# A change to a kernel

A Trainium2 kernel in Tile for eight cores. Each change is traced through the code before it is run; then its result is given, and at the end why.

## The inputs

From the reference program:

~~~python
D_MODEL = 2048
BATCH = 1
SEQ = 512
DEPTH = 1
N_META = 16
BLOCK_Q = 128
SB_HEADS = 8
SB_HEAD_DIM = 128
SB_WIDTH = SB_HEADS * SB_HEAD_DIM
DIFF_HEADS = 8
DIFF_QK_DIM = 64
DIFF_V_DIM = 2 * DIFF_QK_DIM
DIFF_QK_WIDTH = DIFF_HEADS * 2 * DIFF_QK_DIM
DIFF_WIDTH = DIFF_HEADS * DIFF_V_DIM
MIX_WIDTH = SB_WIDTH + DIFF_WIDTH
IN_SIZES = (SB_WIDTH, SB_WIDTH, SB_WIDTH, SB_WIDTH,
            DIFF_QK_WIDTH, DIFF_QK_WIDTH, DIFF_WIDTH, DIFF_WIDTH)
IN_WIDTH = 4 * SB_WIDTH + 2 * DIFF_QK_WIDTH + 2 * DIFF_WIDTH
ROPE_THETA = 500000.0
ROT_DIM = DIFF_QK_DIM // 4
RMS_EPS = 1e-6
SUBLN_EPS = 1e-5
kernel_name = "hybrid_stickbreak_diffattn_layer"
_drawn_inputs = setup_float32
def setup_float32(seed: int = 0) -> dict:
    key = jax.random.key(0)
    ks = jax.random.split(key, 13)
    f32 = jnp.float32
    x = jax.random.normal(ks[0], (BATCH, SEQ, D_MODEL), f32)
    meta = jax.random.normal(ks[1], (N_META, D_MODEL), f32)
    norm_w = 1.0 + 0.02 * jax.random.normal(ks[2], (DEPTH, D_MODEL), f32)
    w_in = jax.random.normal(ks[3], (DEPTH, D_MODEL, IN_WIDTH), f32) * D_MODEL ** -0.5
    q_norm_w = 1.0 + 0.02 * jax.random.normal(ks[4], (DEPTH, DIFF_QK_DIM), f32)
    k_norm_w = 1.0 + 0.02 * jax.random.normal(ks[5], (DEPTH, DIFF_QK_DIM), f32)
    lambda_q1 = 0.1 * jax.random.normal(ks[6], (DEPTH, DIFF_QK_DIM), f32)
    lambda_k1 = 0.1 * jax.random.normal(ks[7], (DEPTH, DIFF_QK_DIM), f32)
    lambda_q2 = 0.1 * jax.random.normal(ks[8], (DEPTH, DIFF_QK_DIM), f32)
    lambda_k2 = 0.1 * jax.random.normal(ks[9], (DEPTH, DIFF_QK_DIM), f32)
    subln_w = 1.0 + 0.02 * jax.random.normal(ks[10], (DEPTH, DIFF_V_DIM), f32)
    w_out = jax.random.normal(ks[11], (DEPTH, MIX_WIDTH, D_MODEL), f32) * MIX_WIDTH ** -0.5
    return {"x": x, "meta": meta, "norm_w": norm_w, "w_in": w_in,
            "q_norm_w": q_norm_w, "k_norm_w": k_norm_w,
            "lambda_q1": lambda_q1, "lambda_k1": lambda_k1,
            "lambda_q2": lambda_q2, "lambda_k2": lambda_k2,
            "subln_w": subln_w, "w_out": w_out}
def setup_float32(seed=0):
    import zlib
    import numpy as np
    out = dict(_drawn_inputs(seed))
    spreads = {}
    factors = {'norm_w': 3.761,
     'q_norm_w': 8.0,
     'k_norm_w': 8.0,
     'lambda_q1': 6.971,
     'lambda_k2': 8.0,
     'subln_w': 22.897}
    for name, (base, spread) in spreads.items():
        noise = np.random.default_rng([zlib.crc32(name.encode()), seed]).standard_normal(out[name].shape)
        drawn = base * np.exp(spread * noise) if base else spread * noise
        out[name] = __import__('jax').numpy.asarray(drawn.astype(out[name].dtype))
    for name, factor in factors.items():
        out[name] = (out[name] * factor).astype(out[name].dtype)
    return out
def setup_inputs():
    return {k: jnp.asarray(v).astype(jnp.bfloat16) for k, v in setup_float32(0).items()}
~~~

## The kernel

This version passes the check below.

~~~python
import math
from contextlib import ExitStack
import ml_dtypes
import numpy as np
from concourse import mybir
import concourse.bass as bass
from concourse.libnrt import PhysicalAddress, logical_to_physical_core_id, get_dma_mask_from_physical
AF = mybir.ActivationFunctionType
ALU = mybir.AluOpType
AX = mybir.AxisListType
BF = mybir.dt.bfloat16
FH = mybir.dt.float16
F32 = mybir.dt.float32
ORDER = """
D00 D01 C0 S00 S10 S20 S30 RB RB RB D10 KD DE0 D11 KD DE3 KD KS KS S21 DE1 DQ0 S01 S31 DQ0 DE2 DQ1 KD DW0 DW1 DQ0 S11 V20 SE2 DW3 SE3 DQ3 DQ3 SE1 SE0 DQ1 DW2 V10 DQ2 DQ3 DQ4 DQ1 V21 SS2 C1 KV DW4 DQ2 DQ2 SS2 DF0 VE2 C1 SS3 V00 TD0 SS3 SS1 DF3 DQ4 SS3 DF2 TD0 DF1 DQ4 TD3 SS2 V11 TD3 TD1 KV TD1 DF4 SS0 G20 SS2 SS3 SS0 SS1 TD2 Kd Kd TD2 V01 SD31 SD31 VE1 SD31 C1 G21 SS2 SS0 G30 SS3 GE2 SS0 SS1 SD30 KV VE0 SD30 G31 SS1 V30 KV SD30 W3 SD11 SD20 GE3 SD11 T30 V31 SD11 SS1 SD20 GE2 SD20 T30 SD21 GE3 VE3 T20 SD21 SD10 T31 G10 SD21 T20 T10 SD01 T31 PV3 SD10 SD10 W2 W1 T21 PV3 T21 SD01 G11 PV3 PV3 SD01 T10 SS0 T11 PV3 GE1 PV3 GE1 T11 SD00 SD00 SD00 PV2 PV3 PV3 T00 W0 PV1 PV2 PV3 PV2 G00 PV2 PV2 PV1 PV1 T00 PV1 PV1 T01 PV2 T01 PV1 G01 GE0 PV2 PV0 PV1 PV2 GE0 PV1 O30 PV2 PV0 PV0 O31 PV0 PV0 PV1 PV0 PV0 O31 O20 O21 PV0 O10 O11 O21 PV0 Y0 O00 O11 O01 O01 Y1
"""
def input_shard_spec():
    eight = ("core_a", "core_b", "hbm")
    return {"w_out": (None, None, eight), "x": (None, None, eight), "meta": (None, eight), "norm_w": (None, eight)}
def _consts():
    pos = np.arange(528, dtype=np.float64)
    inv = 500000.0 ** (-np.arange(0, 16, 2, dtype=np.float64) / 16)
    ang = pos[:, None] * inv[None, :]
    c, s = np.cos(ang), np.sin(ang)
    row = np.concatenate([c, c, -s, s], axis=1)
    tab = np.zeros((128, 5, 32), np.float32)
    for b in range(4):
        tab[:, b] = row[16 + 128 * b:16 + 128 * (b + 1)]
    tab[112:, 4] = row[:16]
    ident = np.eye(128, dtype=np.float32)
    q = np.arange(128)[:, None]
    k = np.arange(128)[None, :]
    m_sb = np.where(k < q, 0.0, 1.0).astype(np.float32)
    m_df = np.where(k <= q, 0.0, -1e30).astype(np.float32)
    cst = np.concatenate([ident, m_sb, m_df], axis=1)
    return tab.reshape(128, 160), cst.astype(ml_dtypes.bfloat16)
def kernel(tc, ins, outs):
    nc = tc.nc
    x, meta, w, wo, out = ins["x"], ins["meta"], ins["w_in"], ins["w_out"], outs[0]
    tab_np, cst_np = _consts()
    tab_d = nc.inline_tensor(tab_np)
    cst_d = nc.inline_tensor(cst_np)
    lam_init = 0.8 - 0.6 * math.exp(0.0)
    SEGS = [(4, 5), (0, 1), (2, 6), (3, 7)]
    with tc.sbuf_pool(name="sbuf", bufs=1) as pool, tc.sbuf_pool(name="work", bufs=2) as wk, \
            tc.psum_pool(name="pst", bufs=2) as pst, tc.psum_pool(name="psa", bufs=3) as psa, \
            tc.psum_pool(name="pss", bufs=1) as pss, tc.psum_pool(name="psm", bufs=1) as psm:
        pid = nc.sync.partition_id()
        xs = pool.tile([128, 4, 256], BF, name="xs")
        wt = pool.tile([128, 16, 8, 128], BF, name="wt")
        mt = pool.tile([128, 256], BF, name="mt")
        idt = pool.tile([128, 128], BF, name="idt")
        ident = idt[:]
        mk = pool.tile([128, 2, 528], BF, name="mk")
        idh = pool.tile([128, 128], FH, name="idh")
        tab = pool.tile([128, 5, 2, 16], F32, name="tab")
        nwb = pool.tile([128, 2], BF, name="nwb")
        wq = pool.tile([128, 2, 64], BF, name="wq")
        lv = pool.tile([128, 4, 64], BF, name="lv")
        sub = pool.tile([128, 1], BF, name="sub")
        subc = pool.tile([128, 1], F32, name="subc")
        Ss = [pool.tile([128, 17 + 128 * (b + 1)], F32, name=f"S{b}") for b in range(4)]
        wot = pool.tile([128, 16, 256], BF, name="wot")
        xv = x[0].rearrange("(b p) d -> p b d", p=128)
        wv = w[0].rearrange("(k p) (s c) -> p k s c", p=128, s=8)
        nc.scalar.dma_start(out=xs[:], in_=xv)
        nc.scalar.dma_start(out=ident, in_=cst_d[:, 0:128])
        nc.scalar.dma_start(out=nwb[:], in_=ins["norm_w"][0].rearrange("(j p) -> p j", p=128))
        nc.vector.memset(mt[:], 0.0)
        nc.scalar.dma_start(out=mt[112:128, :], in_=meta[:, :])
        def load_w(p, j):
            for g in SEGS[p]:
                nc.sync.dma_start(out=wt[:, j::2, g, :], in_=wv[:, j::2, g, bass.ds(pid * 128, 128)])
        def hold_w(p, j):
            for g in SEGS[p]:
                nc.gpsimd.memset(wt[0:1, j, g, 0:1], 0.0)
        mhalf = pool.tile([128, 8], F32, name="mhalf")
        half = pool.tile([128, 1], F32, name="half")
        nwT = pool.tile([128, 2], F32, name="nwT")
        xTm = pool.tile([128, 8, 32], FH, name="xTm")
        xm = [[pool.tile([128, 256], FH, name=f"xm{j}{h}") for h in range(2)] for j in range(2)]
        xmm = pool.tile([128, 2, 16], FH, name="xmm")
        xTp = [[pool.tile([128, 8, 256], FH, name=f"xTp{j}{h}") for h in range(2)] for j in range(2)]
        ssp = pool.tile([128, 5], F32, name="ssp")
        ssa = pool.tile([128, 8, 5], F32, name="ssa")
        mraw = pool.tile([128, 128], FH, name="mraw")
        mrawv = pool.tile([128, 2, 128], FH, name="mrawv")
        rrh = pool.tile([128, 5], FH, name="rrh")
        rrB = pool.tile([128, 512], F32, name="rrB")
        rrM = pool.tile([128, 16], F32, name="rrM")
        aws = [pool.tile([128, 240 + 128 * b + 16], BF, name=f"aw{b}") for b in range(4)]
        wws = [pool.tile([128, 240 + 128 * b + 16], BF, name=f"ww{b}") for b in range(4)]
        PARTS = {b: ((1, 2, 3, 4, 5, 6), (7,)) if b else ((1, 2), (3, 4, 5, 6), (7,)) for b in (3, 2, 1, 0)}
        yall = {b: [pool.tile([128, len(p), 256], BF, name=f"yall{b}{p[0]}") for p in PARTS[b]] for b in PARTS}
        ysem = {bp: 4 + i for i, bp in enumerate((b, p) for b in PARTS for p in PARTS[b])}
        qkB = [pool.tile([128, 2, 128], FH, name=f"qkB{b}") for b in range(5)]
        sbT = [[pool.tile([128, 256], FH, name=f"sbT{s}{h}") for h in range(2)] for s in range(2)]
        sbM = pool.tile([128, 16], FH, name="sbM")
        qkD = [pool.tile([128, 3, 128], FH, name=f"qkD{b}") for b in range(5)]
        raw = [pool.tile([128, 256], FH, name=f"raw{b}") for b in range(5)]
        rw = [pool.tile([128, 256], FH, name=f"rw{b}") for b in range(5)]
        wqk = pool.tile([128, 4, 64], BF, name="wqk")
        m4 = pool.tile([128, 8], F32, name="m4")
        m4e = pool.tile([128, 8], F32, name="m4e")
        vv = [pool.tile([128, 2, 128], BF, name=f"vv{b}") for b in range(5)]
        gss = [pool.tile([128, 4], F32, name=f"gss{b}") for b in range(5)]
        gse = [pool.tile([128, 4], F32, name=f"gse{b}") for b in range(5)]
        rst = [pool.tile([128, 4], F32, name=f"rst{b}") for b in range(5)]
        rr = pool.tile([128, 8], F32, name="rr")
        ms = pool.tile([128, 8], F32, name="ms")
        sst = pool.tile([128, 5], F32, name="sst")
        hr = pool.tile([128, 4], F32, name="hr")
        ls = pool.tile([128, 2], F32, name="ls")
        le = pool.tile([128, 2], F32, name="le")
        nlam = pool.tile([128, 1], F32, name="nlam")
        mps = psm.tile([128, 3, 16], F32, name="mps")
        acc1 = [psa.tile([128, 2, 256], F32, name="acc") for _ in range(2)]
        def wseg(k, p):
            a, b = SEGS[p]
            return wt[:, k, a:b + 1:(b - a), :]
        def xk(k, b):
            return xTp[k % 2][b // 2][:, k // 2, (b % 2) * 128:(b % 2 + 1) * 128]
        def xmk(k):
            return xTm[:, k // 2, (k % 2) * 16:(k % 2 + 1) * 16]
        ET = mybir.EngineType
        load_w(0, 0)
        order = ExitStack()
        order.enter_context(tc.manual_schedule(engines={ET.PE, ET.Activation, ET.DVE, ET.Pool, ET.SP}))
        warm = pool.tile([128, 512], BF, name="warm")
        nc.gpsimd.memset(warm[:], 0.0)
        wps = psa.tile([128, 512], F32, name="acc")
        def heat(n):
            for _ in range(n):
                nc.tensor.matmul(wps[:], warm[:, 0:128], warm[:], start=True, stop=True, skip_group_check=True)
        with tc.collective(replica_groups=[list(range(8))],
                           shared_outs=[t[:] for tt in xTp for t in tt] + [xTm[:], ssa[:]], sems=6) as cc:
            xsem = cc.sems
            def gather(i, dst, src):
                cc.remote_dma_broadcast_einops(dst, src, remote_sem=xsem[i], repeat="R p f -> S p R f")
                cc.wait_inc(xsem[i], 16, acquire=[dst])
            nc.scalar.preload_act_table_set("exp_and_others")
            nc.vector.tensor_copy(nwT[:], nwb[:])
            heat(4)
            for j in range(2):
                for h in range(2):
                    tp = pst.tile([128, 256], BF, name="tp")
                    for b in range(2):
                        nc.tensor.transpose(tp[:, b * 128:(b + 1) * 128], xs[:, 2 * h + b, j * 128:(j + 1) * 128], ident)
                    nc.vector.tensor_scalar_mul(xm[j][h][:], tp[:], nwT[:, j:j + 1])
            gather(0, xTp[0][0][:], xm[0][0][:])
            gather(1, xTp[0][1][:], xm[0][1][:])
            for b in range(4):
                jk = wk.tile([128, 256], BF, name="junka")
                nc.scalar.activation(jk[:], xs[:, b, :], AF.Square, accum_out=ssp[:, b:b + 1])
            jk = wk.tile([128, 256], BF, name="junka")
            nc.scalar.activation(jk[:], mt[:], AF.Square, accum_out=ssp[:, 4:5])
            tp = pst.tile([128, 2, 128], BF, name="tp")
            for j in range(2):
                nc.tensor.transpose(tp[:, j, :], mt[:, j * 128:(j + 1) * 128], ident)
            nc.vector.tensor_mul(xmm[:], tp[:, :, 112:128], nwT[:].unsqueeze(2).broadcast_to([128, 2, 16]))
            hold_w(1, 0)
            hold_w(0, 1)
            for tl in (mraw, mrawv):
                nc.gpsimd.memset(tl[:], 0.0)
            for b in range(4):
                nc.gpsimd.memset(qkD[b][0:64, 0, :], 0.0)
                nc.gpsimd.memset(qkD[b][64:128, 2, :], 0.0)
            nc.gpsimd.memset(mk[:, :, 0:400], 0.0)
            for tl in aws + wws:
                nc.gpsimd.memset(tl[:, 0:112], 0.0)
            for b in range(4):
                nc.gpsimd.memset(Ss[b][:, 16 + 128 * (b + 1):17 + 128 * (b + 1)], 1.0)
            gather(4, ssa[:], ssp[:])
            gather(5, xTm[:], xmm[:].rearrange("p j t -> p (j t)"))
            gather(2, xTp[1][0][:], xm[1][0][:])
            gather(3, xTp[1][1][:], xm[1][1][:])
            hold_w(1, 1)
            load_w(1, 0)
            load_w(0, 1)
            nc.sync.dma_start(out=wq[:, 0, :], in_=ins["q_norm_w"][0].partition_broadcast(128))
            nc.sync.dma_start(out=wq[:, 1, :], in_=ins["k_norm_w"][0].partition_broadcast(128))
            nc.sync.dma_start(out=tab[:].rearrange("p a b c -> p (a b c)"), in_=tab_d[:, :])
            load_w(1, 1)
            nc.sync.dma_start(out=mk[:, :, 400:528], in_=cst_d[:, 128:384].rearrange("p (s c) -> p s c", s=2))
            load_w(2, 0)
            for i, n in enumerate(["lambda_q1", "lambda_k1", "lambda_q2", "lambda_k2"]):
                nc.sync.dma_start(out=lv[:, i, :], in_=ins[n][0].partition_broadcast(128))
            nc.sync.dma_start(out=sub[:], in_=ins["subln_w"].rearrange("o p -> p o"))
            load_w(2, 1)
            load_w(3, 0)
            load_w(3, 1)
            nc.sync.dma_start(out=wot[:], in_=wo[0].rearrange("(t p) c -> p t c", p=128))
            for t_, v_ in ((mhalf, -0.5), (half, 0.5), (ms, 1.0)):
                nc.vector.memset(t_[:], v_)
            nc.vector.tensor_copy(idh[:], ident)
            nc.vector.tensor_reduce(sst[:], ssa[:].rearrange("p r c -> p c r"), AX.X, ALU.add)
            nc.vector.tensor_scalar(ms[:, 0:5], sst[:], 1.0 / 2048, 1e-6, ALU.mult, ALU.add)
            nc.gpsimd.tensor_tensor(rr[:, 0:5], ms[:, 0:5], mhalf[:, 0:5], ALU.pow)
            nc.vector.tensor_scalar_mul(m4[:], ms[:], 4.0 / 128)
            nc.vector.tensor_scalar_mul(m4e[:], ms[:], 4e-5)
            heat(5)
        acc = {}
        def proj(key, p, b, h):
            if h == 0:
                acc[key] = psa.tile([128, 256], F32, name="acc")
            for k in range(h, 16, 2):
                nc.tensor.matmul(acc[key][:], xk(k, b), wseg(k, p), start=(k == 0), stop=(k == 15))
        def D(j, h):
            for k in range(j, 16, 2):
                for b in (2 * h, 2 * h + 1):
                    nc.tensor.matmul(acc1[h][:, b % 2, :], xk(k, b), wseg(k, 0),
                                     start=(k == 0 and b % 2 == 0), stop=(k == 15), skip_group_check=True)
            yield
        def rope(v, b, n):
            t1 = wk.tile([128, n, 16], F32, name="t1")
            t2 = wk.tile([128, n, 2, 8], F32, name="t2")
            cb = tab[:, b, 0:1, :].broadcast_to([128, n, 16])
            sbt = tab[:, b, 1:2, :].broadcast_to([128, n, 16])
            nc.vector.tensor_mul(t1[:], v, cb)
            nc.vector.tensor_mul(t2[:], v.rearrange("p n (h e) -> p n h e", h=2)[:, :, ::-1, :],
                                 sbt.rearrange("p n (h e) -> p n h e", h=2))
            nc.vector.tensor_add(v, t1[:], t2[:].rearrange("p n h e -> p n (h e)"))
        def LO(b):
            return 0 if b < 4 else 2
        def DE(b):
            src = acc1[b // 2][:, b % 2, :]
            if b < 2:
                nc.scalar.activation(raw[b][:], src, AF.Copy, scale=rr[:, b:b + 1])
            else:
                nc.vector.tensor_scalar_mul(raw[b][:], src, rr[:, b:b + 1])
            yield
        def DQ(b):
            lo = LO(b)
            j = wk.tile([128, 256], F32, name="jg")
            nc.scalar.activation(j[:, lo * 64:], raw[b][:, lo * 64:], AF.Square)
            yield
            nc.vector.tensor_reduce(gss[b][:, lo:4], j[:, lo * 64:].rearrange("p (g d) -> p g d", d=64), AX.X, ALU.add)
            yield
            nc.gpsimd.tensor_scalar(gse[b][:, lo:4], gss[b][:, lo:4], 1.0 / 64, 1e-6, ALU.mult, ALU.add)
            nc.gpsimd.tensor_tensor(rst[b][:, lo:4], gse[b][:, lo:4], mhalf[:, lo:4], ALU.pow)
            yield
        def DW(b):
            lo = LO(b)
            nc.vector.tensor_mul(rw[b][:, lo * 64:], raw[b][:, lo * 64:],
                                 wqk[:, lo:4, :].rearrange("p g d -> p (g d)"))
            yield
        def DF(b):
            qkb = qkB[b][:].rearrange("p s (c d) -> p (s c) d", c=2)
            lo = LO(b)
            nc.vector.tensor_mul(qkb[:, lo:4, :], rw[b][:, lo * 64:].rearrange("p (g d) -> p g d", d=64),
                                 rst[b][:, lo:4].unsqueeze(2).broadcast_to([128, 4 - lo, 64]))
            rope(qkb[:, lo:4, 0:16], b, 4 - lo)
            yield
        def C0():
            nc.vector.tensor_scalar_mul(wqk[:, 0:2, :], wq[:, 0:1, :].broadcast_to([128, 2, 64]), 0.125)
            nc.vector.tensor_copy(wqk[:, 2:4, :], wq[:, 1:2, :].broadcast_to([128, 2, 64]))
            nc.vector.tensor_scalar_mul(hr[:], rr[:, 0:4], 0.5)
            yield
        def C1():
            nc.vector.tensor_scalar_mul(subc[:], sub[:], 1.0 - lam_init)
            lj = wk.tile([128, 2, 64], F32, name="lj")
            for i in range(2):
                nc.vector.scalar_tensor_tensor(lj[:, i, :], lv[:, 2 * i, :], 1.0, lv[:, 2 * i + 1, :], ALU.mult,
                                               ALU.mult, accum_out=ls[:, i:i + 1])
            yield
            nc.scalar.activation(le[:], ls[:], AF.Exp)
            yield
            nc.vector.tensor_sub(nlam[:], le[:, 1:2], le[:, 0:1])
            nc.vector.tensor_scalar_add(nlam[:], nlam[:], -lam_init)
            yield
        sacc = {}
        def RB():
            nc.vector.tensor_copy(rrh[:], rr[:, 0:5])
            yield
            tp = pst.tile([128, 512], F32, name="tp")
            for b in range(4):
                nc.tensor.matmul(tp[:, b * 128:(b + 1) * 128], rrh[:, b:b + 1].broadcast_to([128, 128]), idh[:],
                                 start=True, stop=True, skip_group_check=True)
            nc.tensor.matmul(mps[:, 2, :], rrh[:, 4:5].broadcast_to([128, 128]), idh[:, 112:128], start=True, stop=True,
                             skip_group_check=True)
            yield
            nc.scalar.copy(rrB[:], tp[:])
            nc.scalar.copy(rrM[:], mps[:, 2, :])
            yield
        def S(c, j):
            i, h = c // 2, c % 2
            if h == 0 and j == 0:
                sacc[i] = pss.tile([128, 2, 256], F32, name="sacc", offset=0) if i else \
                    psa.tile([128, 2, 256], F32, name="acc")
            for k in range(j, 16, 2):
                nc.tensor.matmul(sacc[i][:, h, :], wt[:, k, i, :], xTp[j][h][:, k // 2, :],
                                 start=(k == 0 and h == 0), stop=(k == 15), skip_group_check=True)
            yield
        def SE(c):
            i, h = c // 2, c % 2
            nc.vector.tensor_mul(sbT[i][h][:], sacc[i][:, h, :], rrB[:, h * 256:(h + 1) * 256])
            yield
        def TD(b):
            tp = pst.tile([128, 2, 128], FH, name="tp")
            for s in range(2):
                nc.tensor.transpose(tp[:, s, :], qkB[b][:, s, :], idh[:])
            yield
            nc.scalar.copy(qkD[b][:, 1, :], tp[:, 1, :])
            nc.scalar.copy(qkD[b][64:128, 0, :], tp[64:128, 0, :])
            nc.scalar.copy(qkD[b][0:64, 2, :], tp[0:64, 0, :])
            yield
        def KD():
            for k in range(16):
                nc.tensor.matmul(mps[:, 0, :], wt[:, k, 5, :], xmk(k), start=(k == 0), stop=(k == 15),
                                 skip_group_check=True)
            yield
            nc.vector.tensor_copy(mraw[:, 112:128], mps[:, 0, :])
            yield
            mnp = pst.tile([128, 128], FH, name="tp")
            nc.tensor.transpose(mnp[:], mraw[:], idh[:])
            yield
            nc.scalar.activation(raw[4][:, 128:256], mnp[:], AF.Copy, scale=rr[:, 4:5])
            yield
        def Kd():
            tp = pst.tile([128, 128], FH, name="tp")
            nc.tensor.transpose(tp[:], qkB[4][:, 1, :], idh[:])
            yield
            nc.scalar.copy(qkD[4][:, 1, 112:128], tp[:, 112:128])
            yield
        def KS():
            for k in range(16):
                nc.tensor.matmul(mps[:, 1, :], wt[:, k, 1, :], xmk(k), start=(k == 0), stop=(k == 15),
                                 skip_group_check=True)
            yield
            nc.vector.tensor_mul(sbM[:], mps[:, 1, :], rrM[:])
            yield
        def KV():
            mps2 = psm.tile([128, 3, 16], F32, name="mps")
            for s in (0, 1):
                for k in range(16):
                    nc.tensor.matmul(mps2[:, s, :], wt[:, k, SEGS[2][s], :], xmk(k), start=(k == 0),
                                     stop=(k == 15), skip_group_check=True)
            yield
            nc.vector.tensor_copy(mrawv[:, :, 112:128], mps2[:, 0:2, :])
            yield
            mnp = pst.tile([128, 2, 128], FH, name="tp")
            for s in range(2):
                nc.tensor.transpose(mnp[:, s, :], mrawv[:, s, :], idh[:])
            yield
            nc.scalar.activation(vv[0][:], mnp[:], AF.Copy, scale=rr[:, 4:5])
            yield
        def V(b, h):
            proj(("v", b), 2, b, h)
            yield
        def VE(b):
            nc.scalar.activation(vv[b + 1][:], acc[("v", b)][:].rearrange("p (s c) -> p s c", s=2), AF.Copy,
                                 scale=rr[:, b:b + 1])
            yield
        scn = [0]
        e5s, es, ss = {}, {}, {}
        def scores(b, lq, km, kf):
            n = 128 * (b + 1)
            if b == 3:
                sc = pss.tile([128, 1024], F32, name=f"scw{scn[0]}", offset=0)
                o = 496
            else:
                sc = pss.tile([128, 512], F32, name=f"sc{scn[0]}", offset=2048 * (scn[0] % 2))
                o = 0
            scn[0] += 1
            nc.tensor.matmul(sc[:, o:o + 16], lq, km, start=True, stop=(b == 3),
                             skip_group_check=True)
            for c in range(b + 1):
                nc.tensor.matmul(sc[:, o + 16 + c * 128:o + 144 + c * 128], lq, kf(c),
                                 start=(b == 3 and c == 0), stop=True, skip_group_check=True)
            return sc[:, o:o + 16 + n]
        def sbk(i, b):
            return sbT[i][b // 2][:, (b % 2) * 128:(b % 2 + 1) * 128]
        def SS(b):
            L = 16 + 128 * (b + 1)
            S_ = Ss[b]
            sc = scores(b, sbk(0, b), sbM[:], lambda c: sbk(1, c))
            yield
            t = wk.tile([128, 528], F32, name="t")
            nc.scalar.activation(t[:, 0:L], sc, AF.Tanh, scale=-0.5 / math.sqrt(128.0))
            yield
            kp = wk.tile([128, 528], F32, name="kp")
            nc.scalar.activation(kp[:, 0:L], t[:, 0:L], AF.Identity, scale=0.5, bias=half[:])
            yield
            nc.vector.tensor_tensor_scan(out=S_[:, 0:L][:, ::-1], data0=kp[:, 0:L][:, ::-1],
                                         data1=mk[:, 0, 528 - L:528][:, ::-1], initial=1.0,
                                         op0=ALU.mult, op1=ALU.max)
            yield
            nc.gpsimd.tensor_tensor(aws[b][:, 112:112 + L], S_[:, 1:L + 1], S_[:, 0:L], ALU.subtract)
            yield
        def SD(b, c):
            L = 16 + 128 * (b + 1)
            sc = scores(b, qkD[b][:, 2 - 2 * c, :], qkD[4][:, 1, 112:128], lambda i: qkD[i][:, 1, :])
            yield
            mx = wk.tile([128, 1], F32, name="mx")
            sm = wk.tile([128, 528], F32, name=f"sm{c}")
            nc.vector.tensor_tensor_reduce(sm[:, 0:L], sc, mk[:, 1, 528 - L:528], -1.0, 3e38, ALU.add, ALU.min, mx[:])
            yield
            e = es[b, c] = wk.tile([128, 528], BF, name=f"e{c}")
            s = ss[b, c] = wk.tile([128, 1], F32, name=f"s{c}")
            nc.scalar.activation(e[:, 0:L], sm[:, 0:L], AF.Exp, scale=-1.0, bias=mx[:], accum_out=s[:])
            yield
        def W(b):
            L = 16 + 128 * (b + 1)
            ri = wk.tile([128, 1], F32, name="ri")
            nc.vector.reciprocal(ri[:], ss[b, 1][:])
            cf = wk.tile([128, 1], F32, name="cf")
            nc.vector.scalar_tensor_tensor(cf[:], ss[b, 0][:], nlam[:], ri[:], ALU.mult, ALU.mult)
            e5 = e5s[b] = pool.tile([128, 1], F32, name=f"e5{b}")
            nc.vector.scalar_tensor_tensor(e5[:], ss[b, 0][:], m4e[:, b:b + 1], ss[b, 0][:], ALU.mult, ALU.mult)
            nc.vector.scalar_tensor_tensor(wws[b][:, 112:112 + L], es[b, 1][:, 0:L], cf[:], es[b, 0][:, 0:L],
                                           ALU.mult, ALU.add)
            yield
        gates = [pool.tile([128, 256], F32, name=f"gates{b}") for b in range(4)]
        mixT = [pool.tile([128, 256], BF, name=f"mixT{b}") for b in range(4)]
        mixall = [pool.tile([128, 8, 256], BF, name=f"mixall{b}") for b in range(4)]
        yb = [pool.tile([128, 256], BF, name=f"yb{b}") for b in range(4)]
        sTs, ys = {}, {}
        def G(b, h):
            proj(("g", b), 3, b, h)
            yield
        def GE(b):
            a = acc[("g", b)]
            tg = wk.tile([128, 256], F32, name="tg")
            nc.scalar.activation(tg[:], a[:], AF.Tanh, scale=hr[:, b:b + 1])
            yield
            nc.vector.scalar_tensor_tensor(gates[b][:], tg[:], 1.0, a[:], ALU.add, ALU.mult)
            yield
        def T(b, vi):
            src = (aws, wws)[vi][b]
            tp = pst.tile([128, 5, 128], BF, name="tp")
            sT = sTs[b, vi] = wk.tile([128, 5, 128], BF, name=f"sT{vi}")
            n = b + 2
            for c in range(n):
                nc.tensor.transpose(tp[:, c, :], src[:, c * 128:(c + 1) * 128], ident)
            yield
            if vi == 0:
                nc.vector.tensor_copy(sT[:, 0:n, :], tp[:, 0:n, :])
            else:
                nc.scalar.copy(sT[:, 0:n, :], tp[:, 0:n, :])
            yield
        def PV(b):
            n = b + 2
            o = psa.tile([128, 256], F32, name="acc")
            for vi in (1, 0):
                for c in range(n):
                    nc.tensor.matmul(o[:, vi * 128:(vi + 1) * 128], sTs[b, vi][:, c, :], vv[c][:, vi, :],
                                     start=(c == 0), stop=(c == n - 1))
            yield
            mix = wk.tile([128, 256], BF, name="mix")
            jo = wk.tile([128, 128], F32, name="jo")
            os_ = wk.tile([128, 1], F32, name="os")
            nc.scalar.activation(jo[:], o[:, 128:256], AF.Square, accum_out=os_[:])
            yield
            oe = wk.tile([128, 1], F32, name="oe")
            nc.vector.scalar_tensor_tensor(oe[:], os_[:], m4[:, b:b + 1], e5s[b][:], ALU.mult, ALU.add)
            yield
            ro = wk.tile([128, 1], F32, name="ro")
            nc.gpsimd.tensor_tensor(ro[:], oe[:], mhalf[:, 0:1], ALU.pow)
            yield
            nc.vector.scalar_tensor_tensor(mix[:, 0:128], o[:, 0:128], hr[:, b:b + 1], gates[b][:, 0:128],
                                           ALU.mult, ALU.mult)
            yield
            nc.vector.scalar_tensor_tensor(mix[:, 128:256], o[:, 128:256], ro[:], gates[b][:, 128:256],
                                           ALU.mult, ALU.mult)
            yield
            tp = pst.tile([128, 2, 128], BF, name="tp")
            for j in range(2):
                nc.tensor.transpose(tp[:, j, :], mix[:, j * 128:(j + 1) * 128], ident)
            yield
            nc.vector.tensor_copy(mixT[b][:, 0:128], tp[:, 0, :])
            nc.vector.tensor_scalar_mul(mixT[b][:, 128:256], tp[:, 1, :], subc[:])
            yield
            if b != 0:
                share(b)
            yield
        def share(b):
            cc.remote_dma_broadcast_einops(mixall[b][:], mixT[b][:], remote_sem=sems[b], repeat="R p f -> S p R f")
            cc.wait_inc(sems[b], 16, acquire=[mixall[b][:]])
        def Y(i):
            for arm in tc.SwitchCoreId(engines=[ET.Pool], n=128):
                rank = arm.logical % 8
                root = arm.logical - rank
                cores = [logical_to_physical_core_id(root + r, arm.node_id_4) for r in range(8)]
                pa = PhysicalAddress.from_phys(cores[0], node_id=arm.node_id_4)
                for b in ((3,), (2, 1, 0))[i]:
                    if rank == 0:
                        for p, t in zip(PARTS[b], yall[b]):
                            cc.wait_inc(sems[ysem[b, p]], sum(bin(get_dma_mask_from_physical(cores[r], cores[0])).count("1")
                                                              for r in p), acquire=[t[:]])
                    else:
                        (p, t), = [(p, t) for p, t in zip(PARTS[b], yall[b]) if rank in p]
                        cc.remote_dma(t[:, rank - p[0], :], yb[b][:], remote_sem=sems[ysem[b, p]], pid=pa.pnc,
                                      routing_id=pa.rid,
                                      dma_engine_mask=get_dma_mask_from_physical(int(arm) % 128, cores[0]))
                if i == 0:
                    share(0)
            yield
        def O(b, h):
            if h == 0:
                ys[b] = psa.tile([128, 256], F32, name="acc")
            for i in range(h * 8, h * 8 + 8):
                j, r = i // 8, i % 8
                nc.tensor.matmul(ys[b][:], mixall[b][:, r, j * 128:(j + 1) * 128], wot[:, j * 8 + r, :],
                                 start=(i == 0), stop=(i == 15))
            yield
            if h == 1:
                nc.vector.tensor_add(yb[b][:], ys[b][:], xs[:, b, :])
                nc.scalar.dma_start(out=out[0, b * 128:(b + 1) * 128, 0:256], in_=yb[b][:])
                yield
        units = {f.__name__: f for f in (D, DE, DQ, DW, DF, C0, C1, RB, S, SE, TD, KD, Kd, KS, KV, V, VE, SS, SD, W, G, GE,
                                         T, PV, O, Y)}
        live = {}
        def emit(text):
            for word in text.split():
                if word not in live:
                    name = word.rstrip("0123456789") if word not in units else word
                    live[word] = units[name](*map(int, word[len(name):]))
                next(live[word], None)
        with tc.collective(replica_groups=[list(range(8))],
                           shared_outs=[t[:] for t in sum(yall.values(), mixall)], sems=13) as cc:
            sems = cc.sems
            heat(3)
            emit(ORDER)
        order.close()
        with tc.If(pid == 0):
            for b in (3, 2, 1, 0):
                for p, t in zip(PARTS[b], yall[b]):
                    nc.sync.dma_start(out=out[0, b * 128:(b + 1) * 128, p[0] * 256:(p[-1] + 1) * 256],
                                      in_=t[:].rearrange("p r c -> p (r c)"))
~~~

## The check

Each version is built for the chip and then run in the instruction-level simulator with its race detector on. The run must end, and the outputs must be finite and agree with the reference within bounds. A version can fail by a data race, a semaphore race, a deadlock, NaN or inf, wrong values, a read of memory that it has not written, or a refusal by the build. The simulator fills memory that was never written with NaN and refuses most reads of bytes that still belong to an earlier tile. Tile gives a tile its slot at its first write; tiles of one tag take their slots in the order in which the code first writes them, while other ready work may be reordered; a deadlock over slots is found when the kernel is built. The race detector takes semaphore waits and drains, with what follows from them, as order. Queue order serves between TensorE's matmuls and transposes, except in the row-tile case below; on another engine it does not order a compute instruction's write after an earlier compute instruction's read, whatever the distance. It also counts as data races, when nothing orders them, two engines on one PSUM bank and 32-partition quadrant, reads included; two matmuls from different row tiles of one tiling mode into one bank and quadrant; and two Pool instructions in which different Q7 cores both read or both write the same 16 partitions, the cores being counted from each operand's start partition. A wait on an engine's compute instruction covers its earlier compute instructions. Most reads of SBUF or PSUM bytes last written under another tensor's name are refused, padding included.

## Change 1, to the kernel above

~~~diff
--- before.py
+++ after.py
@@ -12,7 +12,7 @@
 FH = mybir.dt.float16
 F32 = mybir.dt.float32
 ORDER = """
-D00 D01 C0 S00 S10 S20 S30 RB RB RB D10 KD DE0 D11 KD DE3 KD KS KS S21 DE1 DQ0 S01 S31 DQ0 DE2 DQ1 KD DW0 DW1 DQ0 S11 V20 SE2 DW3 SE3 DQ3 DQ3 SE1 SE0 DQ1 DW2 V10 DQ2 DQ3 DQ4 DQ1 V21 SS2 C1 KV DW4 DQ2 DQ2 SS2 DF0 VE2 C1 SS3 V00 TD0 SS3 SS1 DF3 DQ4 SS3 DF2 TD0 DF1 DQ4 TD3 SS2 V11 TD3 TD1 KV TD1 DF4 SS0 G20 SS2 SS3 SS0 SS1 TD2 Kd Kd TD2 V01 SD31 SD31 VE1 SD31 C1 G21 SS2 SS0 G30 SS3 GE2 SS0 SS1 SD30 KV VE0 SD30 G31 SS1 V30 KV SD30 W3 SD11 SD20 GE3 SD11 T30 V31 SD11 SS1 SD20 GE2 SD20 T30 SD21 GE3 VE3 T20 SD21 SD10 T31 G10 SD21 T20 T10 SD01 T31 PV3 SD10 SD10 W2 W1 T21 PV3 T21 SD01 G11 PV3 PV3 SD01 T10 SS0 T11 PV3 GE1 PV3 GE1 T11 SD00 SD00 SD00 PV2 PV3 PV3 T00 W0 PV1 PV2 PV3 PV2 G00 PV2 PV2 PV1 PV1 T00 PV1 PV1 T01 PV2 T01 PV1 G01 GE0 PV2 PV0 PV1 PV2 GE0 PV1 O30 PV2 PV0 PV0 O31 PV0 PV0 PV1 PV0 PV0 O31 O20 O21 PV0 O10 O11 O21 PV0 Y0 O00 O11 O01 O01 Y1
+D00 D01 C0 S00 S10 S20 S30 RB RB RB D10 KD DE0 D11 KD DE3 KD KS KS S21 DE1 DQ0 S01 S31 DQ0 DE2 DQ1 KD DW0 DW1 DQ0 S11 V20 SE2 DW3 SE3 DQ3 DQ3 SE1 SE0 DQ1 DW2 V10 DQ2 DQ3 DQ4 DQ1 V21 SS2 C1 KV DW4 DQ2 DQ2 SS2 DF0 VE2 C1 SS3 V00 TD0 SS3 SS1 DF3 DQ4 SS3 DF2 TD0 DF1 DQ4 TD3 SS2 V11 TD3 TD1 KV TD1 DF4 SS0 G10 G30 SS2 SS3 SS0 SS1 TD2 Kd Kd TD2 V01 SD31 G11 SD31 VE1 SD31 C1 SS2 SS0 SS3 SS0 SS1 SD30 GE1 G31 GE3 GE1 KV VE0 SD30 SS1 V30 GE3 GE1 KV SD30 W3 SD11 SD20 SD11 T30 V31 SD11 SS1 SD20 SD20 T30 SD21 VE3 T20 SD21 SD10 T31 SD21 T20 T10 SD01 T31 G00 G20 TM3 TM3 PV3 SD10 SD10 W2 W1 T21 PV3 T21 G01 G21 GE0 GE2 GE0 SD01 PV3 PV3 SD01 T10 SS0 T11 PV3 PV3 T11 SD00 SD00 SD00 TM2 TM2 PV2 GE2 GE0 PV3 PV3 T00 W0 TM1 TM1 PV1 PV2 PV3 PV2 PV2 PV2 PV1 PV1 T00 PV1 PV1 T01 PV2 T01 PV1 PV2 TM0 TM0 PV0 PV1 PV2 PV1 O30 PV2 PV0 PV0 O31 PV0 PV0 PV1 PV0 PV0 O31 O20 O21 PV0 O10 O11 O21 PV0 Y0 O00 O11 O01 O01 Y1
 """
 def input_shard_spec():
     eight = ("core_a", "core_b", "hbm")
@@ -51,7 +51,7 @@
         mt = pool.tile([128, 256], BF, name="mt")
         idt = pool.tile([128, 128], BF, name="idt")
         ident = idt[:]
-        mk = pool.tile([128, 2, 528], BF, name="mk")
+        mk = pool.tile([128, 2, 544], BF, name="mk")
         idh = pool.tile([128, 128], FH, name="idh")
         tab = pool.tile([128, 5, 2, 16], F32, name="tab")
         nwb = pool.tile([128, 2], BF, name="nwb")
@@ -84,12 +84,11 @@
         ssp = pool.tile([128, 5], F32, name="ssp")
         ssa = pool.tile([128, 8, 5], F32, name="ssa")
         mraw = pool.tile([128, 128], FH, name="mraw")
-        mrawv = pool.tile([128, 2, 128], FH, name="mrawv")
+        mrawv = pool.tile([128, 2, 2, 16], FH, name="mrawv")
         rrh = pool.tile([128, 5], FH, name="rrh")
         rrB = pool.tile([128, 512], F32, name="rrB")
         rrM = pool.tile([128, 16], F32, name="rrM")
-        aws = [pool.tile([128, 240 + 128 * b + 16], BF, name=f"aw{b}") for b in range(4)]
-        wws = [pool.tile([128, 240 + 128 * b + 16], BF, name=f"ww{b}") for b in range(4)]
+        aw = [pool.tile([128, 288 + 256 * b], BF, name=f"aw{b}") for b in range(4)]
         PARTS = {b: ((1, 2, 3, 4, 5, 6), (7,)) if b else ((1, 2), (3, 4, 5, 6), (7,)) for b in (3, 2, 1, 0)}
         yall = {b: [pool.tile([128, len(p), 256], BF, name=f"yall{b}{p[0]}") for p in PARTS[b]] for b in PARTS}
         ysem = {bp: 4 + i for i, bp in enumerate((b, p) for b in PARTS for p in PARTS[b])}
@@ -102,7 +101,8 @@
         wqk = pool.tile([128, 4, 64], BF, name="wqk")
         m4 = pool.tile([128, 8], F32, name="m4")
         m4e = pool.tile([128, 8], F32, name="m4e")
-        vv = [pool.tile([128, 2, 128], BF, name=f"vv{b}") for b in range(5)]
+        vv = [pool.tile([128, 2, 128], BF, name=f"vv{b}") for b in range(4)]
+        vm = pool.tile([32, 2, 128], BF, name="vm")
         gss = [pool.tile([128, 4], F32, name=f"gss{b}") for b in range(5)]
         gse = [pool.tile([128, 4], F32, name=f"gse{b}") for b in range(5)]
         rst = [pool.tile([128, 4], F32, name=f"rst{b}") for b in range(5)]
@@ -166,8 +166,7 @@
                 nc.gpsimd.memset(qkD[b][0:64, 0, :], 0.0)
                 nc.gpsimd.memset(qkD[b][64:128, 2, :], 0.0)
             nc.gpsimd.memset(mk[:, :, 0:400], 0.0)
-            for tl in aws + wws:
-                nc.gpsimd.memset(tl[:, 0:112], 0.0)
+            nc.gpsimd.memset(mk[:, 1, 528:544], 0.0)
             for b in range(4):
                 nc.gpsimd.memset(Ss[b][:, 16 + 128 * (b + 1):17 + 128 * (b + 1)], 1.0)
             gather(4, ssa[:], ssp[:])
@@ -336,36 +335,37 @@
                     nc.tensor.matmul(mps2[:, s, :], wt[:, k, SEGS[2][s], :], xmk(k), start=(k == 0),
                                      stop=(k == 15), skip_group_check=True)
             yield
-            nc.vector.tensor_copy(mrawv[:, :, 112:128], mps2[:, 0:2, :])
-            yield
-            mnp = pst.tile([128, 2, 128], FH, name="tp")
-            for s in range(2):
-                nc.tensor.transpose(mnp[:, s, :], mrawv[:, s, :], idh[:])
-            yield
-            nc.scalar.activation(vv[0][:], mnp[:], AF.Copy, scale=rr[:, 4:5])
+            for i in (0, 1):
+                nc.vector.tensor_mul(mrawv[:, i, 1 - i, :], mps2[:, i, :], rrM[:])
+            yield
+            mnp = pst.tile([32, 2, 128], FH, name="tp")
+            for i in range(2):
+                nc.tensor.transpose(mnp[:, i, :], mrawv[:, i].rearrange("p s t -> p (s t)"), idh[:])
+            yield
+            nc.scalar.copy(vm[:], mnp[:])
             yield
         def V(b, h):
             proj(("v", b), 2, b, h)
             yield
         def VE(b):
-            nc.scalar.activation(vv[b + 1][:], acc[("v", b)][:].rearrange("p (s c) -> p s c", s=2), AF.Copy,
+            nc.scalar.activation(vv[b][:], acc[("v", b)][:].rearrange("p (s c) -> p s c", s=2), AF.Copy,
                                  scale=rr[:, b:b + 1])
             yield
         scn = [0]
         e5s, es, ss = {}, {}, {}
-        def scores(b, lq, km, kf):
+        def scores(b, lq, km, kf, last):
             n = 128 * (b + 1)
             if b == 3:
                 sc = pss.tile([128, 1024], F32, name=f"scw{scn[0]}", offset=0)
-                o = 496
+                o = 0 if last else 496
             else:
                 sc = pss.tile([128, 512], F32, name=f"sc{scn[0]}", offset=2048 * (scn[0] % 2))
                 o = 0
             scn[0] += 1
-            nc.tensor.matmul(sc[:, o:o + 16], lq, km, start=True, stop=(b == 3),
-                             skip_group_check=True)
+            om, ok = (o + n, o) if last else (o, o + 16)
+            nc.tensor.matmul(sc[:, om:om + 16], lq, km, start=True, stop=(b == 3), skip_group_check=True)
             for c in range(b + 1):
-                nc.tensor.matmul(sc[:, o + 16 + c * 128:o + 144 + c * 128], lq, kf(c),
+                nc.tensor.matmul(sc[:, ok + c * 128:ok + c * 128 + 128], lq, kf(c),
                                  start=(b == 3 and c == 0), stop=True, skip_group_check=True)
             return sc[:, o:o + 16 + n]
         def sbk(i, b):
@@ -373,7 +373,7 @@
         def SS(b):
             L = 16 + 128 * (b + 1)
             S_ = Ss[b]
-            sc = scores(b, sbk(0, b), sbM[:], lambda c: sbk(1, c))
+            sc = scores(b, sbk(0, b), sbM[:], lambda c: sbk(1, c), False)
             yield
             t = wk.tile([128, 528], F32, name="t")
             nc.scalar.activation(t[:, 0:L], sc, AF.Tanh, scale=-0.5 / math.sqrt(128.0))
@@ -385,15 +385,15 @@
                                          data1=mk[:, 0, 528 - L:528][:, ::-1], initial=1.0,
                                          op0=ALU.mult, op1=ALU.max)
             yield
-            nc.gpsimd.tensor_tensor(aws[b][:, 112:112 + L], S_[:, 1:L + 1], S_[:, 0:L], ALU.subtract)
+            nc.gpsimd.tensor_tensor(aw[b][:, L:2 * L], S_[:, 1:L + 1], S_[:, 0:L], ALU.subtract)
             yield
         def SD(b, c):
             L = 16 + 128 * (b + 1)
-            sc = scores(b, qkD[b][:, 2 - 2 * c, :], qkD[4][:, 1, 112:128], lambda i: qkD[i][:, 1, :])
+            sc = scores(b, qkD[b][:, 2 - 2 * c, :], qkD[4][:, 1, 112:128], lambda i: qkD[i][:, 1, :], True)
             yield
             mx = wk.tile([128, 1], F32, name="mx")
             sm = wk.tile([128, 528], F32, name=f"sm{c}")
-            nc.vector.tensor_tensor_reduce(sm[:, 0:L], sc, mk[:, 1, 528 - L:528], -1.0, 3e38, ALU.add, ALU.min, mx[:])
+            nc.vector.tensor_tensor_reduce(sm[:, 0:L], sc, mk[:, 1, 544 - L:544], -1.0, 3e38, ALU.add, ALU.min, mx[:])
             yield
             e = es[b, c] = wk.tile([128, 528], BF, name=f"e{c}")
             s = ss[b, c] = wk.tile([128, 1], F32, name=f"s{c}")
@@ -407,46 +407,77 @@
             nc.vector.scalar_tensor_tensor(cf[:], ss[b, 0][:], nlam[:], ri[:], ALU.mult, ALU.mult)
             e5 = e5s[b] = pool.tile([128, 1], F32, name=f"e5{b}")
             nc.vector.scalar_tensor_tensor(e5[:], ss[b, 0][:], m4e[:, b:b + 1], ss[b, 0][:], ALU.mult, ALU.mult)
-            nc.vector.scalar_tensor_tensor(wws[b][:, 112:112 + L], es[b, 1][:, 0:L], cf[:], es[b, 0][:, 0:L],
+            nc.vector.scalar_tensor_tensor(aw[b][:, 0:L], es[b, 1][:, 0:L], cf[:], es[b, 0][:, 0:L],
                                            ALU.mult, ALU.add)
             yield
-        gates = [pool.tile([128, 256], F32, name=f"gates{b}") for b in range(4)]
+        gates = [pool.tile([128, 256], F32, name=f"gates{i}") for i in range(4)]
         mixT = [pool.tile([128, 256], BF, name=f"mixT{b}") for b in range(4)]
         mixall = [pool.tile([128, 8, 256], BF, name=f"mixall{b}") for b in range(4)]
         yb = [pool.tile([128, 256], BF, name=f"yb{b}") for b in range(4)]
-        sTs, ys = {}, {}
-        def G(b, h):
-            proj(("g", b), 3, b, h)
-            yield
-        def GE(b):
-            a = acc[("g", b)]
+        sTs, sTm, ys = {}, {}, {}
+        def G(i, j):
+            h = i % 2
+            if j == 0:
+                acc["g", i] = psa.tile([128, 256], F32, name="acc")
+            a = acc["g", i]
+            for k in range(j, 16, 2):
+                if i < 2:
+                    nc.tensor.matmul(a[:], wt[:, k, 3, :], xTp[j][h][:, k // 2, :], start=(k == 0), stop=(k == 15))
+                else:
+                    for b in range(2):
+                        nc.tensor.matmul(a[:, b * 128:(b + 1) * 128], xk(k, 2 * h + b), wt[:, k, 7, :],
+                                         start=(k == 0 and b == 0), stop=(k == 15), skip_group_check=True)
+            yield
+        def GE(i):
+            h = i % 2
+            a = acc["g", i]
             tg = wk.tile([128, 256], F32, name="tg")
-            nc.scalar.activation(tg[:], a[:], AF.Tanh, scale=hr[:, b:b + 1])
-            yield
-            nc.vector.scalar_tensor_tensor(gates[b][:], tg[:], 1.0, a[:], ALU.add, ALU.mult)
+            if i < 2:
+                gp = wk.tile([128, 256], F32, name="gp")
+                nc.vector.tensor_mul(gp[:], a[:], rrB[:, h * 256:(h + 1) * 256])
+                yield
+                nc.scalar.activation(tg[:], gp[:], AF.Tanh, scale=0.5)
+                a = gp
+            else:
+                for b in range(2):
+                    cols = slice(b * 128, (b + 1) * 128)
+                    nc.scalar.activation(tg[:, cols], a[:, cols], AF.Tanh, scale=hr[:, 2 * h + b:2 * h + b + 1])
+            yield
+            nc.vector.scalar_tensor_tensor(gates[i][:], tg[:], 1.0, a[:], ALU.add, ALU.mult)
             yield
         def T(b, vi):
-            src = (aws, wws)[vi][b]
-            tp = pst.tile([128, 5, 128], BF, name="tp")
-            sT = sTs[b, vi] = wk.tile([128, 5, 128], BF, name=f"sT{vi}")
-            n = b + 2
+            tp = pst.tile([128, 4, 128], BF, name="tp")
+            sT = sTs[b, vi] = wk.tile([128, 4, 128], BF, name=f"sT{vi}")
+            n = b + 1
+            o = 0 if vi else 32 + 128 * n
             for c in range(n):
-                nc.tensor.transpose(tp[:, c, :], src[:, c * 128:(c + 1) * 128], ident)
+                nc.tensor.transpose(tp[:, c, :], aw[b][:, o + c * 128:o + 128 + c * 128], ident)
             yield
             if vi == 0:
                 nc.vector.tensor_copy(sT[:, 0:n, :], tp[:, 0:n, :])
             else:
                 nc.scalar.copy(sT[:, 0:n, :], tp[:, 0:n, :])
             yield
+        def TM(b):
+            tp = pst.tile([32, 128], BF, name="tp")
+            sT = sTm[b] = wk.tile([32, 128], BF, name="sTm")
+            nc.tensor.transpose(tp[:], aw[b][:, 128 * (b + 1):128 * (b + 1) + 32], ident)
+            yield
+            nc.scalar.copy(sT[:], tp[:])
+            yield
         def PV(b):
-            n = b + 2
+            n = b + 1
             o = psa.tile([128, 256], F32, name="acc")
-            for vi in (1, 0):
-                for c in range(n):
-                    nc.tensor.matmul(o[:, vi * 128:(vi + 1) * 128], sTs[b, vi][:, c, :], vv[c][:, vi, :],
-                                     start=(c == 0), stop=(c == n - 1))
-            yield
-            mix = wk.tile([128, 256], BF, name="mix")
+            for c in range(n):
+                nc.tensor.matmul(o[:, 128:256], sTs[b, 1][:, c, :], vv[c][:, 1, :], start=(c == 0), stop=False,
+                                 skip_group_check=True)
+            nc.tensor.matmul(o[:, 128:256], sTm[b][:], vm[:, 1, :], start=False, stop=True, skip_group_check=True)
+            for c in range(n):
+                nc.tensor.matmul(o[:, 0:128], vv[c][:, 0, :], sTs[b, 0][:, c, :], start=False, stop=False,
+                                 skip_group_check=True)
+            nc.tensor.matmul(o[:, 0:128], vm[:, 0, :], sTm[b][:], start=False, stop=True, skip_group_check=True)
+            yield
+            mix = wk.tile([128, 128], BF, name="mix")
             jo = wk.tile([128, 128], F32, name="jo")
             os_ = wk.tile([128, 1], F32, name="os")
             nc.scalar.activation(jo[:], o[:, 128:256], AF.Square, accum_out=os_[:])
@@ -457,18 +488,15 @@
             ro = wk.tile([128, 1], F32, name="ro")
             nc.gpsimd.tensor_tensor(ro[:], oe[:], mhalf[:, 0:1], ALU.pow)
             yield
-            nc.vector.scalar_tensor_tensor(mix[:, 0:128], o[:, 0:128], hr[:, b:b + 1], gates[b][:, 0:128],
-                                           ALU.mult, ALU.mult)
-            yield
-            nc.vector.scalar_tensor_tensor(mix[:, 128:256], o[:, 128:256], ro[:], gates[b][:, 128:256],
-                                           ALU.mult, ALU.mult)
-            yield
-            tp = pst.tile([128, 2, 128], BF, name="tp")
-            for j in range(2):
-                nc.tensor.transpose(tp[:, j, :], mix[:, j * 128:(j + 1) * 128], ident)
-            yield
-            nc.vector.tensor_copy(mixT[b][:, 0:128], tp[:, 0, :])
-            nc.vector.tensor_scalar_mul(mixT[b][:, 128:256], tp[:, 1, :], subc[:])
+            h, cols = b // 2, slice(b % 2 * 128, b % 2 * 128 + 128)
+            nc.vector.scalar_tensor_tensor(mixT[b][:, 0:128], o[:, 0:128], 0.5, gates[h][:, cols], ALU.mult, ALU.mult)
+            yield
+            nc.vector.scalar_tensor_tensor(mix[:], o[:, 128:256], ro[:], gates[2 + h][:, cols], ALU.mult, ALU.mult)
+            yield
+            tp = pst.tile([128, 128], BF, name="tp")
+            nc.tensor.transpose(tp[:], mix[:], ident)
+            yield
+            nc.vector.tensor_scalar_mul(mixT[b][:, 128:256], tp[:], subc[:])
             yield
             if b != 0:
                 share(b)
@@ -508,7 +536,7 @@
                 nc.scalar.dma_start(out=out[0, b * 128:(b + 1) * 128, 0:256], in_=yb[b][:])
                 yield
         units = {f.__name__: f for f in (D, DE, DQ, DW, DF, C0, C1, RB, S, SE, TD, KD, Kd, KS, KV, V, VE, SS, SD, W, G, GE,
-                                         T, PV, O, Y)}
+                                         T, TM, PV, O, Y)}
         live = {}
         def emit(text):
             for word in text.split():
~~~

### Trace

1. Hunks in order.
 - `ORDER`: gate units move and become `G10 G30 … G11 … G31`, `G00 G20 … G01 G21`; `TM` words are added; `GE` words are regrouped.
 - `mk` grows to 544 columns, `mrawv` becomes [128,2,2,16], and one `aw[b]` of 288+256b columns replaces `aws` and `wws`.
 - `vv` drops to four tiles and `vm` [32,2,128] appears.
 - Memsets: the `aws`/`wws` padding goes, and `mk[:, 1, 528:544]` is added.
 - `KV` scales by `rrM` and transposes to 32 rows; `VE` indexes `vv[b]`.
 - `scores` gains `last`; `SS` writes `aw[b][:, L:2*L]`; `SD` reads mask columns 544-L to 544; `W` writes `aw[b][:, 0:L]`.
 - `G`/`GE` work on token halves, tag "acc" of pool `psa`, with a new `gp`.
 - `T` does n=b+1 blocks; `TM` is new (tag "tp" of `pst`, `sTm`); `PV` writes the SB half feature-major with start=False; `mix` becomes 128 wide.

2. Layout of `aw`. For b=0, L=144 and the width is 288=2L; for b=3, L=528 and the width is 1056=2L. With n=b+1, the softmax weights are keys at 0..128n and meta at 128n..128n+16. The SB weights are meta at 128n+16..128n+32 and keys from 128n+32. `T` uses `o = 0 if vi else 32 + 128 * n`, and `TM` takes the 32 columns at 128n. Every byte is written by `W` or `SS`, so the missing padding memset leaves no unwritten read.

3. `vm`. Does each half meet the right weights? `mrawv[:, i, 1 - i, :]` puts SB v (i=0) into rows 16..31 after transposing and diff v (i=1) into rows 0..15; the other slot stays zero from `nc.gpsimd.memset(tl[:], 0.0)`. `sTm` has softmax meta in rows 0..15 and SB meta in rows 16..31. The products match. `rrM` scales by token along the free dimension, which is right for `mps2`. VectorE has one PSUM input there, within its limit.

4. Masks and scores. For `last=True`, b=3 the keys fill columns 0..512 (bank one) and meta goes to 512..528 (bank two), each with its own start. For b<3, meta starts at o+n with start=True and the keys follow with start=False. The Trainium skill states that a first matmul clears the written bits of the whole 2 KiB bank on the quadrants written, so the keys overwrite. Mask columns 544-L..544 end in the causal block 400..528 and zeros 528..544, both written. This closes.

5. `PV`. The first matmul on `o[:,128:256]` has start=True; the SB half's first has start=False on cleared bits, so it overwrites. The K=32 matmuls sit on row tile 0 only. The SB output is features by queries, and `gates[h][:, cols]` is features by tokens. `0.5 * gp * (1+tanh(0.5*gp))` equals the former `hr*a*(1+tanh(hr*a))`. Nine yields remain, as before.

6. `GE` word counts: GE1 and GE0 need three, GE3 and GE2 need two; `ORDER` has `GE1 … GE3 GE1 … GE3 GE1` and `GE0 GE2 GE0 … GE2 GE0`. Each first word comes after its second `G` word. Fine.

7. Slots of `psa`, bufs=3, tag "acc". The diff leaves `bufs=3`. First writes in order: `wps`, `acc1[0]` (D00), `acc1[1]` (D01), `sacc[0]` (S00, after the last heat), V20, V10, V00, then G10, G30.
 - V20 takes the slot that DE0 and DE1 free.
 - V10 takes the slot that DE3 and DE2 free.
 - SE1 and SE0 free `sacc[0]`; VE2, before V00, frees V2.
 - V00 takes one of those two, G10 the other.
 So at G30 the holders are V1, V0 and G1.

8. Can G30 get a slot? Its first write needs the release of V1 (read by VE1), V0 (read by VE0) or G1 (read by the first GE1 word). The printed stretch is `G10 G30 SS2 SS3 SS0 SS1 TD2 Kd Kd TD2 V01 SD31 G11 SD31 VE1`. No `VE1`, `VE0` or `GE1` word stands earlier. V0 also still needs V01, and G1 needs G11; both are TensorE work behind G30. Only V1 is complete (V11 is earlier), so its reader VE1 on ScalarE must run first.

9. Can VE1 run while TensorE is held at G30? `order.enter_context(tc.manual_schedule(engines={ET.PE, ET.Activation, ...}))` names both engines, so their instructions keep the written order. Ahead of VE1 on ScalarE stand the copies of the second `Kd` (`nc.scalar.copy(qkD[4][:, 1, 112:128], tp[:, 112:128])`) and of the second `TD2`. These read `tp` tiles written by the first `Kd` and first `TD2` transposes, which stand behind G30 on TensorE. The cycle is G30 → slot of V1 → VE1 → ScalarE copy of TD2 → TensorE transposes of TD2 → G30.

10. Does the older order show the same shape? It had G20 alone there, with V1, V0 and G2 holding three slots; G30 came after VE1. That order fits in three, so the count of step 7 agrees with the passing code.

11. Could another tile share the slot? The tag pads to a bank and the five other banks belong to `pst` (2), `pss` (2) and `psm` (1), so no fourth slot exists. Later stretches fit: at `TM2 TM2 PV2 GE2` the holders are G2, PV3 and PV2, since the first GE0 has freed G0.

12. Weighing. The arithmetic and the written bits close. The slot cycle of step 9 depends on fixed order alone, not on timing, and it is met when the kernel is built, before any value is computed. The one reliance is that `manual_schedule` holds the two engines to written order. The forecast is a deadlock over the "acc" slots.

Verdict before the run: it deadlocks (chance of passing: 7 in 100).

### Result

The version deadlocked.

~~~text
concourse.bass_interp.DeadlockException: Deadlock detected!
Tile acc_752 (needed by I-753, InstMatmult from kernel.py::428) is waiting for a slot of tag 'acc' (without tag= or offset=, a tile's tag is its name) of pool 'psa' (bufs=3); all of that tag's slots are held by acc_579, acc_666, acc_743.
If the tiles on a line above must be live at the same time, raise bufs= for their tag or give some of them another tag.
Core 0, ins I-754, InstMatmult from kernel.py::428 deadlocked waiting for instruction I-753, InstMatmult from kernel.py::428 to start in instruction I-754
Core 0, ins I-755, InstMatmult from kernel.py::428 deadlocked waiting for instruction I-754, InstMatmult from kernel.py::428 to start in instruction I-755
Core 0, ins I-759, InstMatmult from kernel.py::428 deadlocked waiting for instruction I-758, InstMatmult from kernels/tile_own_9
~~~

## Trying a fix

Steps 7 to 9 found this fault. acc_752, refused at kernel.py::428, is the tile of `G30`; the holders acc_579, acc_666 and acc_743 are likely V1, V0 and G1. `G30` must follow `VE1`; banks for a fourth slot are lacking.

~~~diff
--- before.py
+++ after.py
@@ -13,5 +13,5 @@
 F32 = mybir.dt.float32
 ORDER = """
-D00 D01 C0 S00 S10 S20 S30 RB RB RB D10 KD DE0 D11 KD DE3 KD KS KS S21 DE1 DQ0 S01 S31 DQ0 DE2 DQ1 KD DW0 DW1 DQ0 S11 V20 SE2 DW3 SE3 DQ3 DQ3 SE1 SE0 DQ1 DW2 V10 DQ2 DQ3 DQ4 DQ1 V21 SS2 C1 KV DW4 DQ2 DQ2 SS2 DF0 VE2 C1 SS3 V00 TD0 SS3 SS1 DF3 DQ4 SS3 DF2 TD0 DF1 DQ4 TD3 SS2 V11 TD3 TD1 KV TD1 DF4 SS0 G10 G30 SS2 SS3 SS0 SS1 TD2 Kd Kd TD2 V01 SD31 G11 SD31 VE1 SD31 C1 SS2 SS0 SS3 SS0 SS1 SD30 GE1 G31 GE3 GE1 KV VE0 SD30 SS1 V30 GE3 GE1 KV SD30 W3 SD11 SD20 SD11 T30 V31 SD11 SS1 SD20 SD20 T30 SD21 VE3 T20 SD21 SD10 T31 SD21 T20 T10 SD01 T31 G00 G20 TM3 TM3 PV3 SD10 SD10 W2 W1 T21 PV3 T21 G01 G21 GE0 GE2 GE0 SD01 PV3 PV3 SD01 T10 SS0 T11 PV3 PV3 T11 SD00 SD00 SD00 TM2 TM2 PV2 GE2 GE0 PV3 PV3 T00 W0 TM1 TM1 PV1 PV2 PV3 PV2 PV2 PV2 PV1 PV1 T00 PV1 PV1 T01 PV2 T01 PV1 PV2 TM0 TM0 PV0 PV1 PV2 PV1 O30 PV2 PV0 PV0 O31 PV0 PV0 PV1 PV0 PV0 O31 O20 O21 PV0 O10 O11 O21 PV0 Y0 O00 O11 O01 O01 Y1
+D00 D01 C0 S00 S10 S20 S30 RB RB RB D10 KD DE0 D11 KD DE3 KD KS KS S21 DE1 DQ0 S01 S31 DQ0 DE2 DQ1 KD DW0 DW1 DQ0 S11 V20 SE2 DW3 SE3 DQ3 DQ3 SE1 SE0 DQ1 DW2 V10 DQ2 DQ3 DQ4 DQ1 V21 SS2 C1 KV DW4 DQ2 DQ2 SS2 DF0 VE2 C1 SS3 V00 TD0 SS3 SS1 DF3 DQ4 SS3 DF2 TD0 DF1 DQ4 TD3 SS2 V11 TD3 TD1 KV TD1 DF4 SS0 G10 SS2 SS3 SS0 SS1 TD2 Kd Kd TD2 V01 SD31 G11 SD31 VE1 G30 SD31 C1 SS2 SS0 SS3 SS0 SS1 SD30 GE1 G31 GE3 GE1 KV VE0 SD30 SS1 V30 GE3 GE1 KV SD30 W3 SD11 SD20 SD11 T30 V31 SD11 SS1 SD20 SD20 T30 SD21 VE3 T20 SD21 SD10 T31 SD21 T20 T10 SD01 T31 G00 G20 TM3 TM3 PV3 SD10 SD10 W2 W1 T21 PV3 T21 G01 G21 GE0 GE2 GE0 SD01 PV3 PV3 SD01 T10 SS0 T11 PV3 PV3 T11 SD00 SD00 SD00 TM2 TM2 PV2 GE2 GE0 PV3 PV3 T00 W0 TM1 TM1 PV1 PV2 PV3 PV2 PV2 PV2 PV1 PV1 T00 PV1 PV1 T01 PV2 T01 PV1 PV2 TM0 TM0 PV0 PV1 PV2 PV1 O30 PV2 PV0 PV0 O31 PV0 PV0 PV1 PV0 PV0 O31 O20 O21 PV0 O10 O11 O21 PV0 Y0 O00 O11 O01 O01 Y1
 """
 def input_shard_spec():
~~~

`VE1` frees V1 before `G30`, so V0, G1 and G3 fill the three slots; `GE1` and `VE0` free two before `V30`, and `G31` still follows `G30`. At `PV3` the holders are G0, G2 and PV3, at `PV1` they are PV3, PV2 and PV1; each later first write finds a slot. The "tp" slots also fit. The remaining risk is a second fault that the deadlock hid, most likely in the 32-row matmuls of `PV` or the written bits. Chance of passing: 83 in 100.

The patched version passed the check.

The run confirms that moving `G30` behind `VE1` cures the deadlock and that no second fault was hidden; the patched version was not run on a chip. The forecast's "at `PV1` they are PV3, PV2 and PV1" is false: PV3's last read, its sixth word, stands before `PV2`. What is given up is `G30` ahead of `TD2`; moving `VE1` ahead of `G30`, untested, is another place.

## Why change 1 failed

The deciding rule is in the message and in the check's text: a tile takes its slot at its first write, and all slots of the tag are held. The fixed order comes from `tc.manual_schedule`. Before the change one gate, G20, stood at this place and G30 started after VE1; that protected these lines.

On a chip. The build stops while the instructions are being ordered, so no program exists and nothing reaches a chip.

The trace in hindsight. The verdict was right. Step 8 decided it by listing V1, V0 and G1 as holders at G30; step 9 closed the cycle. Step 11 lists one holder too many: six `PV3` words stand before that `PV2`, and the sixth makes the last read of PV3's accumulator, so in written order only G2 is still unread there; the stretch fits all the more. Step 9 rests on what `manual_schedule` does, whose source is not printed; step 12 says so, and the message supports it. Step 11's claim that later stretches fit quotes one stretch; the patched version keeps that stretch and ends its run. The open doubts of steps 2 to 6, on layout, masks, `vm` and the start flags, are settled for the simulator by that pass, since the patch touches `ORDER` alone.

To carry over. When an order string under a manual schedule is rearranged, list the tiles of each tag that are not yet finished with at every first write. Where they hold all of the tag's slots, check that at least one of them can be finished, its last use included, without any work that follows that write on the writing engine.
